# A change to a kernel

A Trainium2 kernel in raw Bass. Each change is traced through the code before it is run; then its result is given, and at the end why.

## The inputs

From the reference program:

~~~python
D_MODEL = 1024
BATCH = 1
SEQ = 512
DEPTH = 1
CHUNK = 64
Q_BLOCK = 128
EPS = 1e-6
D_MIX = D_MODEL
M_HEADS = 4
M_WIDTH = D_MIX // 2
M_HEAD_DIM = M_WIDTH // M_HEADS
CONV_WIDTH = 4
A_HEADS = 4
A_WIDTH = D_MIX - M_WIDTH
A_HEAD_DIM = A_WIDTH // A_HEADS
A_QK_DIM = A_HEAD_DIM // 2
IN_SIZES = (2 * M_WIDTH, M_WIDTH, M_WIDTH, M_HEADS, M_HEADS, A_WIDTH, A_WIDTH, A_WIDTH)
IN_COLS = sum(IN_SIZES)
IN_SPLITS = tuple(int(s) for s in np.cumsum(IN_SIZES)[:-1])
N_GROUPS = 4
EXPERTS_PER_GROUP = 8
N_EXPERTS = N_GROUPS * EXPERTS_PER_GROUP
TOP_K = 2
D_EXPERT = D_MODEL // 2
MOE_BLOCK = 256
PLE_DIM = 256
MIX_WIDTH = D_MODEL
POOL_WIDTH = MIX_WIDTH // 2
POOL_WINDOWS = (2, 4, 8, 16)
N_POOL_GROUPS = len(POOL_WINDOWS)
POOL_GROUP = POOL_WIDTH // N_POOL_GROUPS
HEAD_DIM = 64
ATTN_WIDTH = MIX_WIDTH - POOL_WIDTH
N_Q_HEADS = ATTN_WIDTH // HEAD_DIM
N_KV_HEADS = 2
GQA_GROUP = N_Q_HEADS // N_KV_HEADS
KV_WIDTH = N_KV_HEADS * HEAD_DIM
WINDOW = 128
BLOCK = 128
def setup_inputs(seed=0):
    out = dict(first_inputs(seed))
    for name, value in second_inputs(seed + 1).items():
        if name != "x":
            out[name + "_2"] = value
    return out
def setup_inputs(seed=0):
    import zlib
    import numpy as np
    out = dict(_drawn_inputs(seed))
    spreads = {}
    factors = {'norm1_w': 2.843,
     'b_igate': 64.0,
     'conv_b': 4.494,
     'm_norm_w': 3.349,
     'q_norm_w': 5.755,
     'k_norm_w': 4.75,
     'lambda_q1': 5.272,
     'a_norm_w': 3.881,
     'norm2_w': 3.847,
     'b_group': 6.177,
     'b_expert': 4.472,
     'attn_sinks_2': 200.0,
     'ln1_b_2': 2.889,
     'ln2_b_2': 3.154,
     'b_ple_gate_2': 8.0}
    for name, (base, spread) in spreads.items():
        noise = np.random.default_rng([zlib.crc32(name.encode()), seed]).standard_normal(out[name].shape)
        drawn = base * np.exp(spread * noise) if base else spread * noise
        out[name] = __import__('jax').numpy.asarray(drawn.astype(out[name].dtype))
    for name, factor in factors.items():
        out[name] = (out[name] * factor).astype(out[name].dtype)
    return out
~~~

## The kernel

This version passes the check below. Parts that the changes do not touch are left out, as marked.

~~~python
from contextlib import ExitStack
import numpy as np
import concourse.bass as bass
from concourse import mybir
F32 = mybir.dt.float32
BF16 = mybir.dt.bfloat16
F32R = mybir.dt.float32r
I32 = mybir.dt.int32
ALU = mybir.AluOpType
ACT = mybir.ActivationFunctionType
AX = mybir.AxisListType.X
P = 128
T = 512
D = 1024
TT = T // P
DT = D // P
RING = 6
UNIT = 4096
# ... lines 19 to 79 left out
def build(nc, A, out):
# ... lines 81 to 83 left out
    def sem(name):
        return ctx.enter_context(nc.semaphore(name))
    with ctx:
# ... lines 87 to 95 left out
        ring_r = [as_r(f"ring_r{s}", s * UNIT, UNIT) for s in range(RING)]
# ... lines 97 to 193 left out
        split_hi = [ring_r[k] for k in HI_SLOTS]
        ring_two = as_r("ring_two", 0, 2 * UNIT)
        HTS = [v[:, :].rearrange("p (k t) -> p k t", k=DT) for v in (ring_r[X_SLOT], HI[0])]
        HTS2 = [v[:, :].rearrange("p (k t) -> p k t", k=DT) for v in (ring_r[X2_SLOT], HI[0])]
# ... lines 198 to 219 left out
        sumsq = sem("sumsq")
        ms_ready = sem("ms_ready")
        root_done = sem("root_done")
        xn_ready = sem("xn_ready")
        dve_step = sem("dve_step")
        silu_done = sem("silu_done")
        row_dve = sem("row_dve")
        row_act = sem("row_act")
        rows_done = sem("rows_done")
        lam_prod = sem("lam_prod")
        nmax_ready = sem("nmax_ready")
        ad_ready = sem("ad_ready")
        w_ready = sem("w_ready")
        fin_d_sq = sem("fin_d_sq")
        fin_m_sq = sem("fin_m_sq")
        fin_in = sem("fin_in")
        fin_ready = sem("fin_ready")
        x_kept = sem("x_kept")
        hn_ready = sem("hn_ready")
        weighted = sem("weighted")
        h_out = sem("h_out")
        r_dve = sem("r_dve")
        r_act = sem("r_act")
        oh_ready = sem("oh_ready")
        tab_ready = sem("tab_ready")
        wts_ready = sem("wts_ready")
        slots_hot = sem("slots_hot")
        idx_kept = [sem(f"idx_kept{k}") for k in range(2)]
        waits_met = sem("waits_met")
        ids_ready = sem("ids_ready")
        rows_asked = sem("rows_asked")
        rows_in = sem("rows_in")
        xt_full = sem("xt_full")
# ... lines 253 to 258 stand in the diff
        down_raw_used = sem("down_raw_used")
        gate_full = sem("gate_full")
        up_full = sem("up_full")
        gu_out = sem("gu_out")
        sum_full = sem("sum_full")
        sg_ready = sem("sg_ready")
        hid_gated = sem("hid_gated")
        hid_hi = sem("hid_hi")
        hid_ready = sem("hid_ready")
        y_full = sem("y_full")
        y_left = sem("y_left")
        y_out = sem("y_out")
        results_in = sem("results_in")
        zero_set = sem("zero_set")
        zeroed = sem("zeroed")
        last_hot = sem("last_hot")
        slot_kept = sem("slot_kept")
        toks_made = sem("toks_made")
        hot_ready = sem("hot_ready")
        yw_hi = sem("yw_hi")
        yw_lo = sem("yw_lo")
        yg_in = [sem(f"yg_in{t}") for t in range(TT)]
        x3_ready = sem("x3_ready")
        consts2 = sem("consts2")
        bias2 = sem("bias2")
        pool_step = sem("pool_step")
        wp_in = sem("wp_in")
        pool_ready = sem("pool_ready")
        nmax2 = sem("nmax2")
        exp2 = sem("exp2")
        pr2_ready = sem("pr2_ready")
        ln_in = sem("ln_in")
        ln_ready = sem("ln_ready")
# ... lines 292 to 298 left out
        w2_hi = sem("w2_hi")
        w2_lo = sem("w2_lo")
# ... lines 301 to 315 left out
        def open_turn(pe, key, bank):
            turn[key] = (bank, turns_of[bank])
            if turns_of[bank]:
                pe.wait_ge(empty[bank], turns_of[bank])
            turns_of[bank] += 1
            return ps[:, bank, :]
# ... lines 322 to 351 left out
        def hi_of(u, off, n):
            p, r = divmod(off, part_size(u))
            return ring_two[:, hi_at[u][p] + r:hi_at[u][p] + r + n]
        def raw_of(u, off, n, of=None):
            a = off + (HALF if u == "kv2" else 0)
            return ring[:, place[u][0], a:a + n] if of is None else of[place[u][0]][:, a:a + n]
        def weight(u, rest, off, n):
            return raw_of(u, off, n, ring_r) if rest else hi_of(u, off, n)
# ... lines 360 to 392 left out
        def _(pe):
            def transposes(key, bank, src, n, width=P, idn=None):
                o = open_turn(pe, key, bank)
                idn = ident[:, :] if idn is None else idn
# ... lines 397 to 407 left out
            o = open_turn(pe, "gates", 6)
# ... lines 409 to 418 left out
            o = open_turn(pe, "lam", 7)
            fill_turn(pe.matmul(o[:, 0:2], ones[0:1, :], LAMP[:, 0:2], start=True, stop=True), "lam")
            jobs = [0]
            def project(u, n, key, channel_major, parts=(0, 1), bank=None):
# ... lines 423 to 426 left out
                w = [v[:, :].rearrange("p (k c) -> p k c", k=DT) for v in (split_hi[j % 2], ring_r[place[u][0]])]
                if 0 in parts:
                    o = open_turn(pe, key, jobs[0] % 2 if bank is None else bank)
                    jobs[0] += 1
                o = ps[:, turn[key][0], :]
                for i, (wp, xp) in enumerate(((0, 0), (1, 0), (0, 1))):
                    if jobs[0] == 1 and i != 1:
# ... lines 434 to 444 left out
            for n in range(4):
                project("mq", n, ("mq", n), True, bank=n)
                if n == 0:
                    left(pe, "gates")
                    for g, bank in ((0, 4), (1, 5)):
                        o = open_turn(pe, ("grow", g), bank)
# ... lines 451 to 457 left out
            o = open_turn(pe, "gcols", 4)
# ... lines 459 to 470 left out
            def scores(n):
# ... lines 472 to 474 left out
                if kind == "d":
# ... lines 476 to 478 left out
                    for c, bank in ((0, b0), (1, b1)):
                        r = slice(c * QK, (c + 1) * QK)
                        o = open_turn(pe, ("S", n, c), bank)
# ... lines 482 to 484 left out
                else:
                    if h == 0 and i:
                        pe.wait_ge(w_ready, i)
                    o = open_turn(pe, ("S", n, 0), b0)
# ... lines 489 to 493 left out
                    o = open_turn(pe, ("S", n, 1), b1)
                    fill_turn(pe.matmul(o[:, 0:W], QKM[:, h, i * P:W], QKM[:, HEADS + h, 0:W],
                                        start=True, stop=True), ("S", n, 1))
            def out_piece(c, t, k0, k1, bank):
                w = unit(pe, f"out{c}").rearrange("p (k c) -> p k c", k=DT)
                key = ("o", c, t)
                if k0 == 0:
# ... lines 501 to 503 left out
                    open_turn(pe, key, bank)
# ... lines 505 to 524 left out
            def outputs(n):
# ... lines 526 to 533 left out
                if h == 0:
                    open_turn(pe, ("O", i, kind), O_BANKS[i % 2])
# ... lines 536 to 580 left out
            open_turn(pe, "route", 7)
# ... lines 582 to 591 left out
            def extra(n):
                c, t = divmod(n, TT)
                o = open_turn(pe, ("pl", n), n % 4)
# ... lines 595 to 603 left out
            o = open_turn(pe, "rank", 6)
# ... lines 605 to 612 left out
            o = open_turn(pe, "slots", 7)
# ... lines 614 to 619 left out
            o = open_turn(pe, "last", 5)
# ... lines 621 to 628 left out
            def expert_block(e, g, odd, last, ahead):
                raw = expert_slots(odd)
                def product(u, part):
                    until(pe, w_lo if part else w_hi, e * 7 + (2 * u + 3))
                    w = (ring_r[raw[u]] if part else HI[u])[:, :].rearrange("p (k c) -> p k c", k=DT)
# ... lines 634 to 653 left out
                if ahead is not None:
# ... lines 655 to 657 left out
                w_rest = ring_r[raw[2]][:, :].rearrange("p (k c) -> p k c", k=FT)
# ... lines 659 to 664 left out
                                            start=(f == 0), stop=False)
                ins.then_inc(down_raw_used, 1)
                until(pe, hid_ready, g + 1)
                for c in range(2):
                    for a in range(2):
                        for f in range(FT):
                            ins = pe.matmul(ps[0:BLK, 4 + c, :], HIDS[:, a, f, :], w_top[:, f, c * 512:(c + 1) * 512],
                                            start=False, stop=(a == 1 and f == FT - 1))
                    ins.then_inc(y_full, 1)
            pe.wait_ge(tab_ready, 1)
            pe.wait_ge(consts2, N_CONSTS2)
            turn_rows(0)
            each_expert(pe, expert_block)
            def from_last(v, k, start, stop):
                return pe.matmul(ps[:, X3_BANKS[k], :], v[:, k // 4, k % 4 * P:(k % 4 + 1) * P], S01, start=start, stop=stop)
            def from_sums(t, k):
                pe.matmul(ps[:, X3_BANKS[k], t * P:(t + 1) * P], X[:, t, k * P:(k + 1) * P], ident[:, :], start=False, stop=False)
            pe.wait_ge(hot_ready, 1)
            for k in range(DT):
                pe.wait_ge(yw_hi, k // 4 + 1)
                if X3_BANKS[k] in (4, 5):
                    pe.wait_ge(yw_lo, X3_BANKS[k] - 3)
                open_turn(pe, ("x3", k), X3_BANKS[k])
                from_last(YWH, k, True, False)
            for t in range(TT - 1):
                pe.wait_ge(x3_ready, t + 1)
                for k in range(DT):
                    from_sums(t, k)
            pe.wait_ge(x3_ready, TT)
            pe.wait_ge(yw_lo, 2)
            for k in range(DT):
                from_sums(TT - 1, k)
            for k in range(DT):
# ... lines 698 to 705 stand in the diff
            def piece(u, c, m0, m1):
                j, key = SPLIT_2.index(u), (u, c)
                width = 2 * P if u == "kv2" else 512
                if m0 == 0:
                    open_turn(pe, key, jobs[0] % 2)
                    jobs[0] += 1
                bank = turn[key][0]
                for q in range(m0, m1):
                    p, r = divmod(q, 12)
                    i, k = r // 4, 4 * p + r % 4
                    if r == 0 and c == (3 if u == "pool2" else 0):
                        pe.wait_ge(w2_hi, 2 * j + p + 1)
                        pe.wait_ge(w2_lo, 2 * j + p + 1)
                    w = weight(u, PASSES[i][0], k * width + c * P, P)
                    if key == ("q2", 0) and i == 0:
                        pe.wait_ge(x3_hi, k + 1)
                    if key == ("q2", 0) and i == 2:
                        left(pe, ("x3", k))
                    ins = pe.matmul(ps[:, bank, :], w, HTS2[PASSES[i][1]][:, k, :], start=(q == 0), stop=(q == 23))
                if m1 == 24:
                    fill_turn(ins, key)
                    last_turn[u] = key
            def scores2(n):
                j, i = divmod(n, TT)
                lo = P if i == 0 else 0
                if n == 0:
                    left(pe, "k2s")
                if i == 0:
                    left(pe, ("q2", j))
                for a in range(2):
                    r = slice(a * QK, (a + 1) * QK)
                    o = open_turn(pe, ("S2", n, a), 2 + (2 * n + a) % 3)
                    fill_turn(pe.matmul(o[:, lo:2 * P], Q2[r, j, i * P:(i + 1) * P],
                                        (K2 if a == j // 2 else K2S)[r, (i - 1) * P + lo:(i + 1) * P],
                                        start=True, stop=True), ("S2", n, a))
            def turned2(n):
                j, i = divmod(n, TT)
                pe.wait_ge(pr2_ready, 2 * n + 2)
                o = open_turn(pe, ("PT", n), 5 + n % 2)
# ... lines 745 to 749 left out
            def outputs2(n):
# ... lines 751 to 755 left out
                if i == 0:
                    open_turn(pe, ("O2", j), bank)
# ... lines 758 to 764 left out
                if i == TT - 1:
                    fill_turn(ins, ("O2", j))
            def swapped_keys():
                left(pe, ("kv2", 0))
                o = open_turn(pe, "k2s", jobs[0] % 2)
                jobs[0] += 1
                for a in range(2):
                    ins = pe.matmul(o[a * QK:(a + 1) * QK, :], ident[:, (1 - a) * QK:(2 - a) * QK], K2, start=True, stop=True)
                fill_turn(ins, "k2s")
            def mixed_in(c, t, ks):
                u, key = f"mix{c}", ("o2", c, t)
                if key not in turn:
                    if c == 0 and t < 2:
                        bank = jobs[0] % 2
                        jobs[0] += 1
                    else:
                        bank = (4, 5, 2, 3)[t]
                    open_turn(pe, key, bank)
                for k in ks:
                    if c == 0:
                        left(pe, ("O2", k - 4) if k >= 4 else ("pw", k))
                    mix = (MIXH[:, k, t * P:(t + 1) * P],
                           (MIXL_ATT[:, k - 4, :] if k >= 4 else MIXL_POOL[:, k, :])[:, t * P:(t + 1) * P])
                    for i, (a, b) in enumerate(PASSES):
                        ins = pe.matmul(ps[:, turn[key][0], :], mix[b], weight(u, a, k * 512, 512),
                                        start=(k == 4 and i == 0), stop=(k == (0 if c else 7) and i == 2))
                return ins
            def pool_out(g):
                pe.wait_ge(pool_ready, 4 - g)
                if g:
                    o = open_turn(pe, ("pw", g), jobs[0] % 2)
                    jobs[0] += 1
                else:
# ... lines 798 to 811 stand in the diff
                    scores2(n)
                if 2 <= n <= 17:
                    turned2(n - 2)
                if n < 16:
                    for work in FILLS_2[n]:
                        piece(*work)
                for g, at in PW_AT.items():
                    if at == n:
                        pool_out(g)
                if n == 14:
                    for p in range(2):
                        pe.wait_ge(w2_hi, 2 * SPLIT_2.index("mix0") + p + 1)
                        pe.wait_ge(w2_lo, 2 * SPLIT_2.index("mix0") + p + 1)
                for t, ks in MIX_AT.get(n, ()):
                    mixed_in(0, t, ks)
                if n >= 3:
                    outputs2(n - 3)
            def turn_ln1(t):
                pe.wait_ge(ln_ready, t + 1)
                for c in range(2):
                    transposes(("h1", t, c), (6, 0, 6, 2)[t] + c, X[:, t, c * 512:(c + 1) * 512], 4)
            def up_first(f, lo, hi, last):
                for i, (a, b) in enumerate(PASSES):
                    for k in range(DT):
                        ins = pe.matmul(ps[:, f, lo:hi], weight("up0", a, k * 512 + f * P, P), HTS2[b][:, k, lo:hi],
                                        start=(i == 0 and k == 0), stop=(i == 2 and k == DT - 1))
                if last:
                    fill_turn(ins, ("up", f))
            for t in range(TT):
                fill_turn(mixed_in(0, t, (0, 7)), ("o2", 0, t))
            last_turn["mix0"] = ("o2", 0, TT - 1)
            pe.wait_ge(w2_hi, 2 * SPLIT_2.index("mix1") + 2)
            pe.wait_ge(w2_lo, 2 * SPLIT_2.index("mix1") + 2)
# ... lines 845 to 850 left out
            pe.wait_ge(w2_lo, 2 * SPLIT_2.index("up0") + 2)
# ... lines 852 to 854 left out
            for f in range(2):
                open_turn(pe, ("up", f), f)
# ... lines 857 to 861 left out
            for j, u in enumerate(FF_UNITS):
# ... lines 863 to 865 left out
                pe.wait_ge(w2_lo, 2 * SPLIT_2.index(u) + 2)
                if u[:-1] == "up":
                    for f in range(4):
# ... lines 869 to 872 left out
                        o = open_turn(pe, key, f)
# ... lines 874 to 892 left out
                for t in (2, 3, 0, 1) if n % 4 == 0 else range(TT):
                    for c in range(2):
                        if n % 4 == 0:
                            open_turn(pe, ("dn", half_, t, c), 2 * t + c)
# ... lines 897 to 905 left out
            for c in range(2):
                u = f"gate{c}"
                pe.wait_ge(w2_hi, 2 * SPLIT_2.index(u) + 2)
                pe.wait_ge(w2_lo, 2 * SPLIT_2.index(u) + 2)
                for t in range(TT):
# ... lines 911 to 915 left out
                    o = open_turn(pe, ("gt", n), n % 4)
# ... lines 917 to 1035 left out
        def _(pool):
# ... lines 1037 to 1120 left out
            def move_rows(e, g, odd, last, ahead):
                until(pool, y_left, g * 2 + 1)
                scatter_results()
                if ahead is None:
# ... lines 1125 to 1154 left out
            for n, g in enumerate((3, 2, 1, 0)):
# ... lines 1156 to 1166 left out
                pool.tensor_tensor(DP[:, g, :], dst, U2[:, g, :], ALU.subtract).then_inc(pool_ready, 1)
# ... lines 1168 to 1170 left out
        def _(act):
# ... lines 1172 to 1327 left out
            store_rows(0)
            store_rows(1)
            act.wait_ge(sumsq, TT + 8 + TT - 1)
            for c in range(2):
                left(act, ("o", c, TT - 1))
                acc = (7, 82)[c]
                act.activation(JUNK3[:, c * 512:(c + 1) * 512], X[:, TT - 1, c * 512:(c + 1) * 512], ACT.Square,
                               accum_out=st[:, acc:acc + 1]).then_inc(sumsq, 1)
                if c == 0:
                    store_rows(2)
            for t in range(TT):
                leave(act.activation(PET[:, :, t * P:(t + 1) * P],
                                     filled(act, ("pt", t))[:, 0:2 * P].rearrange("p (k t) -> p k t", k=2), ACT.Copy), ("pt", t))
            leave(act.activation(HT[:, 4:8, (TT - 1) * P:T],
                                 filled(act, ("h2", TT - 1, 1)).rearrange("p (k t) -> p k t", k=4), ACT.Copy), ("h2", TT - 1, 1))
            store_rows(3)
            def extra_out(n):
                if n >= 3:
                    act.wait_ge(ple_out[n % 3], 16 * (n // 3))
                leave(act.activation(PLE3[:, n % 3, :], filled(act, ("pl", n)), ACT.Copy), ("pl", n))
            act.wait_ge(r_dve, 1)
            act.activation(EXPG, D4, ACT.Exp).then_inc(r_act, 1)
            def weights_hi(e, part, odd):
                u, a, b = PARTS[part]
                s, c = expert_slots(odd)[u], slice(a, b)
                if a == 0:
                    act.wait_ge(slot_in[s], raw_loads(e, odd, s))
                act.activation(HI[u][:, c], ring[:, s, c], ACT.Copy).then_inc(w_hi, 1)
            def rows_hi(g):
                act.wait_ge(xt_full, g + 1)
                act.activation(XTS[:, :, 0, :], ps[:, 6, :].rearrange("p (k b) -> p k b", k=DT), ACT.Copy).then_inc(xt_hi, 1)
            def part_hi(j, p):
                u = SPLIT_2[j]
                s, loads = place[u]
                if p == 0:
                    act.wait_ge(slot_in[s], loads)
                if j == 2 and p == 0:
                    used_up(act, "kv2")
                elif j == 3 and p == 0:
                    used_up(act, "q2")
                elif j >= 4 and p == 0:
                    used_up(act, SPLIT_2[j - 2])
                a = p * part_size(u)
                act.activation(hi_of(u, a, part_size(u)), raw_of(u, a, part_size(u)), ACT.Copy).then_inc(w2_hi, 1)
            def block_act(e, g, odd, last, ahead):
                def gate_or_up(u):
                    act.wait_ge((gate_full, up_full)[u], g + 1)
                    act.activation(GUS[:, u, :].rearrange("r (f p) -> r f p", f=FT),
                                   ps[:, u, :].rearrange("r (p f) -> r f p", f=FT), ACT.Copy).then_inc(gu_out, 1)
                if ahead is None:
                    act.wait_ge(gate_raw_used, g + 1)
                    part_hi(0, 0)
                gate_or_up(0)
                if ahead:
                    weights_hi(e + 1, 0, 1 - odd)
                if ahead is None:
                    part_hi(0, 1)
                gate_or_up(1)
                act.wait_ge(sum_full, g * 3 + 1)
                act.activation(SG, ps[:, 2, 0:FT * BLK].rearrange("p (f b) -> p f b", f=FT),
                               ACT.Silu).then_inc(sg_ready, 1)
                if ahead:
                    weights_hi(e + 1, 1, 1 - odd)
                for pair in range(2):
                    act.wait_ge(hid_gated, g * 2 + (pair + 1))
                    f = slice(2 * pair, 2 * pair + 2)
                    act.activation(HIDS[:, 0, f, :], HIDG[:, f, :], ACT.Copy).then_inc(hid_hi, 1)
                if ahead is None:
                    for c in range(2):
                        act.wait_ge(y_full, g * 2 + (c + 1))
                        act.activation(YWH[:, c, :], ps[0:BLK, 4 + c, :], ACT.Copy, scale=slot_last[:, 0:1]).then_inc(yw_hi, 1)
                    return
                rows_hi(g + 1)
                if ahead:
                    for part in range(2, 5):
                        weights_hi(e + 1, part, 1 - odd)
                act.wait_ge(y_out, g * 16 + 16)
                for c in range(2):
                    act.wait_ge(y_full, g * 2 + (c + 1))
                    act.activation(YB[:, c, :], ps[0:BLK, 4 + c, :], ACT.Copy).then_inc(y_left, 1)
                if ahead:
                    for part in range(5, 7):
                        weights_hi(e + 1, part, 1 - odd)
            filled(act, "route")
            act.wait_ge(h_out, 16 * TT)
            for part in range(7):
                if part == 5:
                    filled(act, "slots")
                    act.wait_ge(last_hot, 1)
                weights_hi(0, part, 0)
                extra_out(part)
                if part == 2:
                    act.wait_ge(r_dve, 2)
                    act.activation(P2, DM, ACT.Exp).then_inc(r_act, 1)
            extra_out(7)
            act.wait_ge(tab_ready, 1)
            rows_hi(0)
            act.preload_act_table(ACT.Silu)
            for k in range(3):
                act.wait_ge(ple_out[k], 16 * len(range(k, 2 * TT, 3)))
            each_expert(act, block_act)
            blocks = act.value_load(tab[0:1, 0, NE:NE + 1], min_val=0, max_val=BLOCKS_MAX)
            act.wait_ge(up_raw_used, blocks)
            part_hi(1, 0)
            part_hi(1, 1)
            act.wait_ge(rows_in, blocks * 16 + 16)
            for k in range(DT):
                act.activation(HTS2[0][:, k, :], filled(act, ("x3", k)), ACT.Copy).then_inc(x3_hi, 1)
            act.dma_start(WP2, A["w_pool_2"][0].rearrange("g c d -> c g d")).then_inc(wp_in, 16)
# ... lines 1437 to 1445 stand in the diff
                dst, src = (v.rearrange("p (a b q) -> p a b q", a=2, b=2)[:, :, lo:2, :]
                            for v in (PT2[:, n % 2, :], filled(act, ("PT", n))))
                leave(act.activation(dst, src, ACT.Copy), ("PT", n))
            def pool_hi(g):
                act.activation(MIXH[:, g, :], filled(act, ("pw", g)), ACT.Copy,
                               scale=prm[:, R_PS + g:R_PS + g + 1]).then_inc(poolw_hi, 1)
            for n in range(19):
                if n < 16:
                    lo = P if n % TT == 0 else 0
                    b = 32 + 8 * (n % 3)
                    if n >= 2:
                        pt_out(n - 2)
                    act.wait_ge(nmax2, n + 1)
                    for a in range(2):
                        act.activation(SC2[:, n % 3, a, lo:], SC2[:, n % 3, a, lo:], ACT.Exp,
                                       bias=st[:, b + 2 + a:b + 3 + a], accum_out=st[:, b + 4 + a:b + 5 + a]).then_inc(exp2, 1)
                    act.activation(st[:, b + 6:b + 8], st[:, b + 6:b + 8], ACT.Exp).then_inc(exp2, 1)
                elif n <= 17:
                    pt_out(n - 2)
                for c, at in Q2_ENDS.items():
                    if at == n:
                        leave(act.activation(Q2[:, c, :], filled(act, ("q2", c)), ACT.Copy), ("q2", c))
                for c, at in U2_ENDS.items():
                    if at == n:
# ... lines 1470 to 1475 stand in the diff
                for g, at in PW_AT.items():
                    if at == n:
# ... lines 1478 to 1485 stand in the diff
            ff_unit_hi(0)
            for t in range(TT):
                for c in range(2):
                    act.activation(HTS2[0][:, 4 * c:4 * c + 4, t * P:(t + 1) * P],
                                   filled(act, ("h1", t, c)).rearrange("p (k t) -> p k t", k=4), ACT.Copy).then_inc(h1_hi, 1)
            for j, u in enumerate(FF_UNITS):
                ff_unit_hi(j + 1)
                if u[:-1] == "up":
                    for f in range(4 * int(u[-1]), 4 * int(u[-1]) + 4):
                        if f >= 2:
                            act.wait_ge(at_ready, f - 1)
                        leave(act.activation(SQR[:, f % 2, :], filled(act, ("up", f)), ACT.Relu), ("up", f))
                        act.wait_ge(sqr_ready, f + 1)
                        act.activation(ATS[0][:, f % 16, :], SQR[:, f % 2, :], ACT.Copy).then_inc(at_hi, 1)
                if u == "up7":
                    for dst, nm in ((LNG2, "ln2_g_2"), (LNB2, "ln2_b_2"), (BG, "b_ple_gate_2")):
                        act.dma_start(dst, A[nm].to_broadcast([P, D])).then_inc(late_in, 16)
            for t in range(TT):
                for c in range(2):
                    key = ("h5", t, c)
                    a = (slice(None), slice(4 * c, 4 * c + 4), slice(t * P, (t + 1) * P))
                    o = filled(act, key).rearrange("p (k t) -> p k t", k=4)
                    act.activation(H5S[0][a], o, ACT.Copy).then_inc(h5_hi, 1)
                if t == 1:
                    ff_unit_hi(len(FF_UNITS) + 1)
            for n in range(2 * TT):
                left(act, ("gt", n))
                act.activation(GT[:, n % 2, :], GT[:, n % 2, :], ACT.Sigmoid).then_inc(gate_act, 1)
        @block.vector
        def _(vec):
            steps = [0]
            def step(ins):
                ins.then_inc(dve_step, 1)
# ... lines 1519 to 1550 left out
            def lo_1(j, part):
# ... lines 1552 to 1554 left out
                vec.tensor_tensor(ring_r[s][:, c], ring[:, s, c], split_hi[j % 2][:, c].bitcast(F32),
                                  ALU.subtract).then_inc(w1_lo, 1)
            lo_1(0, 0)
            lo_1(0, 1)
            for t in range(TT):
                vec.wait_ge(x1_hi, t + 1)
                a = (slice(None), slice(None), slice(t * P, (t + 1) * P))
                vec.tensor_tensor(HTS[1][a], HT[a], HTS[0][a].bitcast(F32), ALU.subtract).then_inc(x1_lo, 1)
            leave(vec.tensor_copy(GTOK, filled(vec, "gates")[:, 0:TT * 8].rearrange("p (t g) -> p t g", t=TT)), "gates")
            left(vec, "lam")
            step(vec.tensor_tensor(lamc[:, 3:4], lamc[:, 1:2], lamc[:, 0:1], ALU.subtract))
# ... lines 1566 to 1587 left out
            step(vec.scalar_tensor_tensor(out=RF, in0=RF, scalar=0.0, in1=RT, op0=ALU.min, op1=ALU.subtract))
# ... lines 1589 to 1592 left out
            step(vec.tensor_tensor(wrow[:, :], RI, RB, ALU.subtract))
# ... lines 1594 to 1650 left out
                leave(vec.tensor_tensor_reduce(AM[n % 2][:, 0:W], filled(vec, ("S", n, 1))[:, 0:W], DD[:, 0:W], HD ** -0.5, 0.0,
                                               ALU.mult, ALU.add, st[:, d:d + 1]), ("S", n, 1))
# ... lines 1653 to 1788 left out
            vec.tensor_tensor(D4, LG[:, :, 0:NG], over(RS[:, 0, :].unsqueeze(2), TT, NG), ALU.subtract).then_inc(r_dve, 1)
# ... lines 1790 to 1811 left out
            vec.tensor_tensor(DM, RS[:, 3, :], RS[:, 2, :], ALU.subtract).then_inc(r_dve, 1)
# ... lines 1813 to 1819 left out
            step(vec.tensor_tensor(ROOM, BEF, ROOM, ALU.subtract))
# ... lines 1821 to 1825 left out
            step(vec.tensor_copy(dest[:, :, :], RS[:, 6:8, :]))
            step(vec.tensor_scalar(slot_at[:, 0, :, :], dest[:, :, :], BLK - 1, None, ALU.bitwise_and))
            step(vec.tensor_scalar(slot_at[:, 1, :, :], dest[:, :, :], BLK.bit_length() - 1, None, ALU.logical_shift_right))
            pos, blk = (slot_at[:, a, :, :].rearrange("p k t -> p (k t)").unsqueeze(2) for a in range(2))
            step(vec.tensor_tensor(POS1H, over(pos, 2 * TT, BLK), over(IOS.unsqueeze(1), 2 * TT, BLK), ALU.is_equal))
            step(vec.tensor_tensor(BLK1H, over(blk, 2 * TT, BLOCKS_HELD),
                                   over(IOS[:, 0:BLOCKS_HELD].unsqueeze(1), 2 * TT, BLOCKS_HELD), ALU.is_equal))
            vec.tensor_tensor(BLKV, BLK1H, over(ROWV.unsqueeze(2), 2 * TT, BLOCKS_HELD), ALU.mult).then_inc(slots_hot, 1)
            step(vec.tensor_copy(tab[:, 1, 0:NE], NB[0:1]))
            vec.tensor_scalar(tab[:, 0, 1:NE + 1], BEF[0:1], 1.0 / BLK, None, ALU.mult).then_inc(tab_ready, 1)
            vec.wait_ge(r_act, 2)
            step(vec.tensor_reduce(RS[:, 4, :], EXPG, AX, ALU.add))
            step(vec.scalar_tensor_tensor(out=RS[:, 5, :], in0=P2, scalar=1.0, in1=RS[:, 4, :], op0=ALU.add, op1=ALU.mult))
            step(vec.reciprocal(wts[:, 0, :], RS[:, 5, :]))
            vec.tensor_tensor(wts[:, 1, :], wts[:, 0, :], P2, ALU.mult).then_inc(wts_ready, 1)
            step(vec.tensor_scalar(LAST, RS[:, 6:8, :], BEF[:, NE - 1:NE], -float(BLK), ALU.subtract, ALU.is_ge))
            vec.wait_ge(wts_ready, 1)
            step(vec.tensor_tensor(LASTV[:, :, 0].rearrange("p (k t) -> p k t", k=2), LAST, wts[:, :, :], ALU.mult))
            vec.tensor_tensor(LASTV[:, :, 1].rearrange("p (k t) -> p k t", k=2), LAST, over(ROWV[:, TT:].unsqueeze(1), 2, TT),
                              ALU.mult).then_inc(last_hot, 1)
            leave(vec.tensor_scalar(ROWF, filled(vec, "slots")[0:BLK, 0:BLOCKS_HELD], float(NO_ROW), None, ALU.add), "slots")
            left(vec, "slots")
            step(vec.tensor_scalar(HALF2, ROWF, float(T), -float(T), ALU.is_ge, ALU.mult))
            vec.tensor_tensor(idx[:, 0, :], ROWF[:, 0:1], HALF2[:, 0:1], ALU.add).then_inc(idx_kept[0], 1)
            step(vec.tensor_copy(ids[:, :, 1], ROWF))
            vec.tensor_tensor(ids[:, :, 0], ROWF, HALF2, ALU.add).then_inc(ids_ready, 1)
            def weights_lo(e, part, odd):
                u, a, b = PARTS[part]
                s, c = expert_slots(odd)[u], slice(a, b)
                vec.wait_ge(w_hi, e * 7 + (part + 1))
                vec.tensor_tensor(ring_r[s][:, c], ring[:, s, c], HI[u][:, c].bitcast(F32),
                                  ALU.subtract).then_inc(w_lo, 1)
            def rows_lo(g):
# ... lines 1859 to 1870 stand in the diff
                if ahead is None:
                    part_lo(0, 0)
                vec.wait_ge(sg_ready, g + 1)
                for pair in range(2):
                    vec.wait_ge(sum_full, g * 3 + (pair + 2))
                    f = slice(2 * pair, 2 * pair + 2)
                    vec.tensor_tensor(HIDG[:, f, :], SG[:, f, :],
                                      ps[:, (3, 7)[pair], 0:FT * BLK].rearrange("p (f b) -> p f b", f=FT)[:, f, :],
                                      ALU.mult).then_inc(hid_gated, 1)
                vec.wait_ge(hid_hi, g * 2 + 2)
                vec.tensor_tensor(HIDS[:, 1, :, :], HIDG, HIDS[:, 0, :, :].bitcast(F32), ALU.subtract).then_inc(hid_ready, 1)
                if ahead is None:
                    return
                rows_lo(g + 1)
                if ahead:
                    for part in range(1, 7):
                        weights_lo(e + 1, part, 1 - odd)
            vec.wait_ge(rows_asked, 1)
            for part in range(3):
                weights_lo(0, part, 0)
            rows_lo(0)
            for part in range(3, 7):
                weights_lo(0, part, 0)
            vec.tensor_copy(slot_last[:, 0:1], filled(vec, "last")[0:BLK, 0:1]).then_inc(slot_kept, 1)
            leave(vec.tensor_scalar(slot_last[:, 1:2], filled(vec, "last")[0:BLK, 1:2], float(T), None, ALU.add), "last")
            each_expert(vec, block_vec)
            vec.wait_ge(toks_made, 1)
            vec.wait_ge(results_in, 1)
            left(vec, "last")
            vec.tensor_scalar(S01, TOKS, slot_last[:, 1:2], None, ALU.is_equal).then_inc(hot_ready, 1)
            def last_lo():
                for c in range(2):
                    vec.wait_ge(yw_hi, c + 1)
                    vec.scalar_tensor_tensor(out=YWL[:, c, :], in0=ps[0:BLK, 4 + c, :], scalar=slot_last[:, 0:1],
                                             in1=YWH[:, c, :].bitcast(F32), op0=ALU.mult, op1=ALU.subtract).then_inc(yw_lo, 1)
# ... lines 1906 to 1914 left out
            part_lo(0, 1)
            for k in range(DT):
                vec.wait_ge(x3_hi, k + 1)
                leave(vec.tensor_tensor(HTS2[1][:, k, :], filled(vec, ("x3", k)), HTS2[0][:, k, :].bitcast(F32),
                                        ALU.subtract), ("x3", k))
            part_lo(1, 0)
            part_lo(1, 1)
# ... lines 1922 to 1930 left out
            def rows_added(r):
                x = X[:, r // 2, r % 2 * 512:(r % 2 + 1) * 512]
                leave(vec.tensor_tensor(x, x, filled(vec, ("xr", r)), ALU.add), ("xr", r))
            for r in range(2 * TT):
                rows_added(r)
            part_lo(2, 0)
            part_lo(2, 1)
            def biased(n):
                j, i = divmod(n, TT)
                lo, b = (P if i == 0 else 0), 32 + 8 * (n % 3)
                if n >= 3:
                    filled(vec, ("PT", n - 3))
                for a in range(2):
                    leave(vec.scalar_tensor_tensor(out=SC2[:, n % 3, a, lo:], in0=filled(vec, ("S2", n, a))[:, lo:2 * P],
                                                   scalar=QK ** -0.5, in1=BM[:, 2 * j + a, lo:], op0=ALU.mult, op1=ALU.add),
                          ("S2", n, a))
                for a in range(2):
                    left(vec, ("S2", n, a))
                snk, nsnk = sink[:, 2 * j:2 * j + 2], st[:, 88 + 2 * j:90 + 2 * j]
                step(vec.tensor_reduce(st[:, b:b + 2], SC2[:, n % 3, :, lo:], AX, ALU.max))
                step(vec.scalar_tensor_tensor(out=st[:, b + 2:b + 4], in0=st[:, b:b + 2], scalar=-1.0, in1=nsnk,
                                              op0=ALU.mult, op1=ALU.min))
                vec.tensor_tensor(st[:, b + 6:b + 8], snk, st[:, b + 2:b + 4], ALU.add).then_inc(nmax2, 1)
            def probabilities(n):
                lo, b = (P if n % TT == 0 else 0), 32 + 8 * (n % 3)
                vec.wait_ge(exp2, 3 * n + 3)
                step(vec.tensor_tensor(st[:, b + 4:b + 6], st[:, b + 4:b + 6], st[:, b + 6:b + 8], ALU.add))
                step(vec.reciprocal(st[:, b + 4:b + 6], st[:, b + 4:b + 6]))
                for a in range(2):
                    vec.tensor_scalar(SC2[:, n % 3, a, lo:], SC2[:, n % 3, a, lo:], st[:, b + 4 + a:b + 5 + a], None,
                                      ALU.mult).then_inc(pr2_ready, 1)
            def pool_rest(g):
                vec.wait_ge(poolw_hi, 4 - g)
                leave(vec.scalar_tensor_tensor(out=MIXL_POOL[:, g, :], in0=filled(vec, ("pw", g)), scalar=prm[:, R_PS + g:R_PS + g + 1],
                                               in1=MIXH[:, g, :].bitcast(F32), op0=ALU.mult, op1=ALU.subtract), ("pw", g))
            for n in range(19):
                if n < 16:
# ... lines 1968 to 1975 stand in the diff
                    leave(vec.tensor_tensor(MIXL_ATT[:, j, :], filled(vec, ("O2", j)), MIXH[:, 4 + j, :].bitcast(F32),
                                            ALU.subtract), ("O2", j))
# ... lines 1978 to 1985 stand in the diff
                                               op0=ALU.mult, op1=ALU.add), key)
            def half_stats(t, c, key):
                left(vec, ("o2", c, t) if key == "o2" else ("dn", 1, t, c))
                step(vec.bn_stats(bn[:, 2 * t + c, :], X[:, t, c * 512:(c + 1) * 512]))
            def ln_stats(name, t):
                b = 48 + 2 * t
                step(vec.bn_aggr(st[:, b:b + 2], bn[:, 2 * t:2 * t + 2, :].rearrange("p a b -> p (a b)")))
                mean_square(root(name, t), st[:, b + 1:b + 2], 1, 1, LN_EPS)
            def ln_apply(name, t, g, b_):
                b = 48 + 2 * t
                step(vec.scalar_tensor_tensor(out=X[:, t, :], in0=X[:, t, :], scalar=st[:, b:b + 1], in1=g,
                                              op0=ALU.subtract, op1=ALU.mult))
                vec.scalar_tensor_tensor(out=X[:, t, :], in0=X[:, t, :], scalar=rooted(root(name, t))[:, 0:1], in1=b_,
                                         op0=ALU.mult, op1=ALU.add).then_inc(ln_ready, 1)
            def ff_unit_lo(j):
                part_lo(5 + j, 0)
                part_lo(5 + j, 1)
            def h1_rest(t):
                for c in range(2):
                    vec.wait_ge(h1_hi, 2 * t + c + 1)
                    a = (slice(None), slice(4 * c, 4 * c + 4), slice(t * P, (t + 1) * P))
                    leave(vec.tensor_tensor(HTS2[1][a], filled(vec, ("h1", t, c)).rearrange("p (k t) -> p k t", k=4),
                                            HTS2[0][a].bitcast(F32), ALU.subtract), ("h1", t, c))
            for r in range(2 * TT):
                left(vec, ("xr", r))
            for t in range(TT):
                residual(0, t, ("o2", 0, t))
                half_stats(t, 0, "o2")
            ff_unit_lo(0)
            vec.wait_ge(ln_in, 32)
            for t in range(TT):
                residual(1, t, ("o2", 1, t))
                half_stats(t, 1, "o2")
# ... lines 2019 to 2023 left out
            for j, u in enumerate(FF_UNITS):
                ff_unit_lo(j + 1)
                n = int(u[-1])
                if u[:-1] == "up":
                    for f in range(4 * n, 4 * n + 4):
# ... lines 2029 to 2032 left out
                        vec.tensor_tensor(ATS[1][:, f % 16, :], SQR[:, f % 2, :],
                                          ATS[0][:, f % 16, :].bitcast(F32), ALU.subtract).then_inc(at_ready, 1)
# ... lines 2035 to 2039 left out
            def h5_rest(t):
                for c in range(2):
                    vec.wait_ge(h5_hi, 2 * t + c + 1)
                    a = (slice(None), slice(4 * c, 4 * c + 4), slice(t * P, (t + 1) * P))
                    leave(vec.tensor_tensor(H5S[1][a], filled(vec, ("h5", t, c)).rearrange("p (k t) -> p k t", k=4),
                                            H5S[0][a].bitcast(F32), ALU.subtract), ("h5", t, c))
# ... lines 2046 to 2086 left out
~~~

## The check

Each version is built for the chip and then run in the instruction-level simulator with its race detector on. The run must end, and the outputs must be finite and agree with the reference within bounds. A version can fail by a data race, a semaphore race, a deadlock, NaN or inf, wrong values, a read of memory that it has not written, or a refusal by the build. The simulator fills memory that was never written with NaN and refuses most reads of bytes that still belong to an earlier tile.

## Change 1, to the kernel above

~~~diff
--- before.py
+++ after.py
@@ -253,6 +253,7 @@
         xt_hi = sem("xt_hi")
         xt_lo = sem("xt_lo")
         w_hi = sem("w_hi")
+        half_lo = sem("half_lo")
         w_lo = sem("w_lo")
         gate_raw_used = sem("gate_raw_used")
         up_raw_used = sem("up_raw_used")
@@ -698,8 +699,7 @@
                 fill_turn(from_last(YWL, k, False, True), ("x3", k))
             def last_rows(r):
                 t, c = divmod(r, 2)
-                o = open_turn(pe, ("xr", r), jobs[0] % 2)
-                jobs[0] += 1
+                o = open_turn(pe, ("xr", r), 4 + r % 4)
                 for n, v in enumerate((YWH, YWL)):
                     ins = pe.matmul(o, S01[:, t * P:(t + 1) * P], v[:, c, :], start=(n == 0), stop=(n == 1))
                 fill_turn(ins, ("xr", r))
@@ -798,14 +798,16 @@
                     o = open_turn(pe, ("pw", g), 4)
                 fill_turn(pe.matmul(o, WP2[:, g, :], DP[:, g, :], start=True, stop=True), ("pw", g))
             piece("q2", 0, 0, 24)
+            for r in range(TT):
+                last_rows(r)
             piece("kv2", 0, 0, 24)
+            for r in range(TT, 2 * TT):
+                last_rows(r)
             piece("kv2", 1, 0, 24)
             swapped_keys()
             left(pe, ("kv2", 1))
             transposes("vt", jobs[0] % 2, VT, TT)
             jobs[0] += 1
-            for r in range(2 * TT):
-                last_rows(r)
             pe.wait_ge(wp_in, 16)
             for n in range(19):
                 if n < 16:
@@ -1437,9 +1439,9 @@
             leave(act.activation(Q2[:, 0, :], filled(act, ("q2", 0)), ACT.Copy), ("q2", 0))
             leave(act.activation(K2, filled(act, ("kv2", 0)), ACT.Copy), ("kv2", 0))
             leave(act.activation(VT, filled(act, ("kv2", 1)), ACT.Copy), ("kv2", 1))
+            part_hi(2, 0)
             leave(act.activation(K2S, filled(act, "k2s"), ACT.Copy), "k2s")
             leave(act.activation(V2, filled(act, "vt").rearrange("p (t d) -> p t d", t=TT), ACT.Copy), "vt")
-            part_hi(2, 0)
             part_hi(2, 1)
             def pt_out(n):
                 lo = 1 if n % TT == 0 else 0
@@ -1470,6 +1472,8 @@
                         leave(act.activation(U2[:, c, :], filled(act, ("pool2", c)), ACT.Copy), ("pool2", c))
                 if n in (6, 7):
                     part_hi(3, n - 6)
+                if n in (15, 16):
+                    part_hi(4, n - 15)
                 if n >= 6 and (n - 6) % 4 == 0:
                     j = (n - 6) // 4
                     act.activation(MIXH[:, 4 + j, :], filled(act, ("O2", j)), ACT.Copy).then_inc(att_hi, 1)
@@ -1478,8 +1482,6 @@
                         pool_hi(g)
             act.dma_start(LNB1, A["ln1_b_2"].to_broadcast([P, D])).then_inc(ln_in, 16)
             act.dma_start(LNG1, A["ln1_g_2"].to_broadcast([P, D])).then_inc(ln_in, 16)
-            part_hi(4, 0)
-            part_hi(4, 1)
             def ff_unit_hi(j):
                 part_hi(5 + j, 0)
                 part_hi(5 + j, 1)
@@ -1859,12 +1861,19 @@
                 vec.wait_ge(xt_hi, g + 1)
                 vec.tensor_tensor(XTS[:, :, 1, :], ps[:, 6, :].rearrange("p (k b) -> p k b", k=DT),
                                   XTS[:, :, 0, :].bitcast(F32), ALU.subtract).then_inc(xt_lo, 1)
-            def part_lo(j, p):
+            def part_lo(j, p, piece=None):
                 u = SPLIT_2[j]
                 a, n = p * part_size(u), part_size(u)
+                if piece is not None:
+                    a, n = a + piece * n // 2, n // 2
                 vec.wait_ge(w2_hi, 2 * j + p + 1)
-                vec.tensor_tensor(raw_of(u, a, n, ring_r), raw_of(u, a, n), hi_of(u, a, n).bitcast(F32),
-                                  ALU.subtract).then_inc(w2_lo, 1)
+                ins = vec.tensor_tensor(raw_of(u, a, n, ring_r), raw_of(u, a, n), hi_of(u, a, n).bitcast(F32), ALU.subtract)
+                if piece == 0:
+                    ins.then_inc(half_lo, 1)
+                else:
+                    if piece == 1:
+                        vec.wait_ge(half_lo, 2 * (j - 3) + p + 1)
+                    ins.then_inc(w2_lo, 1)
             def block_vec(e, g, odd, last, ahead):
                 if ahead:
                     weights_lo(e + 1, 0, 1 - odd)
@@ -1968,8 +1977,10 @@
                     biased(n)
                 if 1 <= n <= 16:
                     probabilities(n - 1)
-                if n in (7, 8):
-                    part_lo(3, n - 7)
+                if 7 <= n < 11:
+                    part_lo(3, (n - 7) // 2, (n - 7) % 2)
+                if n in (16, 17):
+                    part_lo(4, n - 16)
                 if n >= 6 and (n - 6) % 4 == 0:
                     j = (n - 6) // 4
                     vec.wait_ge(att_hi, j + 1)
@@ -1978,8 +1989,6 @@
                 for g, at in PW_AT.items():
                     if at == n:
                         pool_rest(g)
-            part_lo(4, 0)
-            part_lo(4, 1)
             def residual(c, t, key, scale=ALPHA):
                 s = slice(c * 512, (c + 1) * 512)
                 leave(vec.scalar_tensor_tensor(out=X[:, t, s], in0=X[:, t, s], scalar=scale, in1=filled(vec, key),
~~~

### Trace

1. The hunks in order.
- A new semaphore `half_lo`.
- `last_rows(r)` takes bank `4 + r % 4` instead of `jobs[0] % 2`, and no longer increments `jobs`.
- The eight `last_rows` calls move up: r=0..3 after q2 chunk 0, r=4..7 after kv2 chunk 0.
- Scalar: `part_hi(2, 0)` moves ahead of the K2S and V2 copies.
- Scalar: `part_hi(4, 0)` and `part_hi(4, 1)` move from after the loop to n=15 and n=16.
- Vector: `part_lo` gains half pieces, and unit 3 is cut into four pieces at n=7..10.
- Vector: `part_lo(4, 0)` and `part_lo(4, 1)` move to n=16 and n=17.

2. Bank parity. The old block added 8 to `jobs[0]`, an even number, so every later `jobs[0] % 2` keeps its value. With q2 on parity b, kv2/0 is on 1-b, kv2/1 on b, k2s on 1-b and vt on b, before and after. The kv2/1 turn needs q2/0 left, k2s needs kv2/0 left, and vt needs kv2/1 left. Scalar makes those three copies before the moved `part_hi(2, 0)`. No cycle arises from parity.

3. Banks 4 to 7 for the rows. Are they still in use by the x3 turns? x3 has eight turns, each filling 4 x 128 columns of fp32, a whole bank. PE's q2/0 loop runs `left(pe, ("x3", k))` for every k at i==2, before the first `last_rows`. In addition `open_turn` waits `empty[bank]`. The y sums that once lay in banks 4 and 5 were covered by `pe.wait_ge(yw_lo, X3_BANKS[k] - 3)`. Closed.

4. The second trip. r=4 reopens bank 4 and waits for the release of r=0, which is vector's `rows_added(0)`. Vector reaches it after `part_lo(1, 0)`, `part_lo(1, 1)` and lines 1922 to 1930, which are left out. The x3 leaves and `part_lo(1, ...)` need w2_hi 3 and 4, which scalar gives before its x3_hi copies. PE's kv2/0 needs w2_lo 3 and 4 from the same vector parts. Nothing printed on vector before `rows_added(0)` needs k2s, vt or r=4, so r=0..3 drain and r=4..7 follow. What the unseen vector lines wait for cannot be shown, which leaves a small doubt.

5. Later turns on those banks. S2 with n=1, a=0 uses 2 + 2 % 3 = bank 4, PT uses 5 and 6, and pw/0 uses 4. Each passes through `open_turn`, hence waits for the vector release of the last row turn. Scalar's PT reads use the turn's full count, which PE alone raises. Different releasers of a bank are separated by PE's wait. No bank conflict.

6. Data of the rows. S01 is covered by `pe.wait_ge(hot_ready, 1)`, and YWH and YWL by yw_hi and yw_lo 2, all before the x3 finish. Vector's `X` update may now run earlier. PE's reads of X in `from_sums` precede the fill of x3 k, and PE issues the rows after them. The Trainium skill states that matmuls complete in program order, so `filled(vec, ("xr", r))` covers them.

7. `part_hi(2, 0)` earlier. It waits slot_in for unit 2 and `used_up(act, "kv2")`, whose last turn is kv2/1, already awaited by the VT copy. Its target is guarded by that same wait as before. PE's k2s and vt fills do not need K2S first. The slot_in producer is left out; no printed line ties it to K2S.

8. `part_hi(4, p)` at n=15 and 16. The order of units is q2, kv2, pool2, mix0, mix1, up0: `part_lo(5 + j)` starts the FF units, and mix0 is the one awaited at n=14 in the loop. So `used_up(act, SPLIT_2[2])` waits for the last pool2 turn. Could that lie behind n=15? Pool2 pieces come from `FILLS_2[n]` with n<16, and PE's steps up to n=15 need scalar work of at most n=14: `turned2(13)` needs pr2_ready 28, made by vector at n=14 from exp2 of scalar n=13; `outputs2(12)` needs PT 12, copied at scalar n=14. Scalar at n=15 therefore does not hold up PE's n=15. The load of mix1 into its raw slot is issued in unseen lines; pool2 or q2 use is over by then too.

9. `part_lo(4, 0)` at vector n=16 waits w2_hi 9, from scalar n=15, which needs nmax2 = 16 from vector n=15. `part_lo(4, 1)` at n=17 waits w2_hi 10 from scalar n=16, which needs PT 14, needing vector's n=15 probabilities. `probabilities(15)` at n=16 comes before `part_lo(4, 0)`, so PE's `turned2(15)` is served. No cycle.

10. Half pieces. Unit 3, p=0: n=7 takes the first half, n=8 the second; p=1 at n=9 and n=10. The tuple `a + piece * n // 2, n // 2` is evaluated with the old n, so the halves abut and cover the part. `hi_of` at a + n/2 has the same p and remainder n/2, so it addresses the matching hi half. Increments: half_lo 1 and 2, w2_lo 7 and 8. The wait values are 2 * 0 + p + 1 = 1 and 2, each reached before its wait. PE's n=14 waits 7 and 8 remain right, and mix1 gives 9 and 10. The w2_hi 7 and 8 come at scalar n=6 and 7, in time.

11. Is w2_lo possibly early? In code order the second subtract is issued, then `vec.wait_ge(half_lo, ...)`, then `then_inc` attaches to the already issued subtract. So that wait does not hold back w2_lo 8; the p=1 first half at n=9 is covered for PE only by vector order. The two halves are separated by a full `biased(10)` and `probabilities(9)`. That includes `left(vec, ("S2", n, a))`, which waits on releases by later vector instructions. The Trainium skill calls vector a strict FIFO, and its stale-read warning concerns a same-engine read of data just written, which is not the case here: the halves are disjoint. Counting semaphores such as w2_lo already rely on this order: an unseparated `part_lo(2, 0)` and `part_lo(2, 1)` meet waits of 5 and then 6 by PE, meaningful only if the first finishes first. So w2_lo 8 carries the n=9 write. The late wait is useless rather than harmful.

12. Hazard of the new early writes. mix1's hi part replaces data whose last PE reader is pool2, awaited. mix0's hi part was placed behind q2's use, so PE's mix0 reads from n=14 are at other bytes as far as the printed waits show; `hi_at` is left out.

13. Weighing. No certain fault was found. The riskiest new access is PE's read of mix0's first half of part 1, closed by w2_lo 8 from a later vector instruction; next is the row banks, closed by `open_turn` and the x3 `left` waits. Residual doubt lies in how strictly vector completion order is credited and in the unseen loads and vector lines. The forecast is a pass.

Verdict before the run: it passes the check (chance of passing: 77 in 100).

### Result

The version passed the check. It also gave the right result on a Trainium2 chip.

## Why change 1 passed

A near version failed with a data race:

~~~text
RaceCondition: Single-core race (core 0)
WRITE(ring_two_68) without proper synchronization with prior op READ(ring_r1_50) which is PE instruction #3661, but this WRITE is only synchronized with PE instructions through #3648.
Prior Instruction I-2920 :  PE Matmult out=[dt.float32@ps_set+512:[[4096, 128], [1, 512]]] in=[dt.float32r@ring_r4_53_set:[[4096, 128], [1, 512]], dt.float32r@ring_r1_50_set+2048:[[4096, 128], [1, 128]]] start_tensor_calc=False stop_tensor_calc=False tile_size=(128, 128) tile_position=(0, 0) 
[cut]
~~~

From that version to this one:

~~~diff
--- before.py
+++ after.py
@@ -1364,5 +1364,5 @@
                 if p == 0:
                     act.wait_ge(slot_in[s], loads)
-                if j == 2 and p == 1:
+                if j == 2 and p == 0:
                     used_up(act, "kv2")
                 elif j == 3 and p == 0:
@@ -1438,7 +1438,7 @@
             act.dma_start(WP2, A["w_pool_2"][0].rearrange("g c d -> c g d")).then_inc(wp_in, 16)
             leave(act.activation(Q2[:, 0, :], filled(act, ("q2", 0)), ACT.Copy), ("q2", 0))
-            part_hi(2, 0)
             leave(act.activation(K2, filled(act, ("kv2", 0)), ACT.Copy), ("kv2", 0))
             leave(act.activation(VT, filled(act, ("kv2", 1)), ACT.Copy), ("kv2", 1))
+            part_hi(2, 0)
             leave(act.activation(K2S, filled(act, "k2s"), ACT.Copy), "k2s")
             leave(act.activation(V2, filled(act, "vt").rearrange("p (t d) -> p t d", t=TT), ACT.Copy), "vt")
~~~

The tightest place is the earlier `part_hi(2, 0)`. It writes the first part of pool2's high half through `ring_two`, declared `as_r("ring_two", 0, 2 * UNIT)`. That view overlays the bytes of `ring_r1`, at `s * UNIT` for s=1.

The near version issued this write right after the Q2 copy, and its guard `used_up(act, "kv2")` ran only at p == 1. Scalar had then waited for q2 chunk 0 alone, while PE could still be reading kv2 weights.

The message names a PE read of `ring_r1` at +2048, #3661, with synchronisation only through #3648. The distance of 13 fits eight row matmuls plus five kv2 matmuls, the fifth being the named read, so the read is likely kv2 chunk 0's first low-part product. `HALF` and `place` are left out, so that pairing stays likely.

This version restores `if j == 2 and p == 0:` and puts the write after the K2 and VT copies. `filled(act, ("kv2", 1))` then waits for kv2's last turn, and matmuls finish in program order (PSUM page). Either hunk alone may suffice; not run.

The rule comes from the message: a write must be ordered after earlier reads of its bytes. The overlay comes from the code. The moved row turns are held by `open_turn` and `left(pe, ("x3", k))`.

The trace in hindsight. The forecast was right. Step 7 decided it: it names `used_up(act, "kv2")` and the VT copy's wait on kv2/1, the two protections the near version lacked at that write. Step 13 ranked other accesses as riskier.

Step 4 is false in "The x3 leaves and `part_lo(1, ...)` need w2_hi 3 and 4": the leaves wait `x3_hi`, k + 1; w2_hi 3 and 4 are needed by `part_lo(1, 0)` and `part_lo(1, 1)`.

Steps 4, 7, 8 and 12 rested in part on left-out lines: vector's lines before `rows_added`, the loads, the `FILLS_2` table and `hi_at`. The pass settles these doubts for the simulator, and the chip run gave the right result. It also settles that the late `half_lo` wait of step 11 does no harm there.

To carry over. When a write into an overlaid buffer moves earlier on one engine, check which reader's last turn that engine has waited for by then, and that the guard sits at the first part written, not the second.
